# A change to a kernel

A Trainium2 kernel in Tile. Each change is traced through the code before it is run; then its result is given, and at the end why.

## The inputs

From the reference program:

~~~python
D_MODEL = 1024
BATCH = 1
SEQ = 1024
DEPTH = 1
RET_HEADS = 4
RET_DK = 256
RET_DV = 512
RET_CHUNK = 128
RET_QK_W = RET_HEADS * RET_DK
RET_V_W = RET_HEADS * RET_DV
ATT_GROUPS = ((128, 1), (512, 4), (2048, 16))
N_ATT_GROUPS = len(ATT_GROUPS)
ATT_HEADS_PER_GROUP = 4
ATT_HEAD_DIM = 128
ATT_GROUP_W = ATT_HEADS_PER_GROUP * ATT_HEAD_DIM
N_ATT_HEADS = N_ATT_GROUPS * ATT_HEADS_PER_GROUP
REL_BUCKETS = 32
REL_MAX_DIST = 2048
D_FF = 4 * D_MODEL
N_BRANCHES = 2
RMS_EPS = 1e-6
GN_EPS = 1e-5
ROPE_BASE = 10000.0
IN_SIZES = ([RET_QK_W, RET_QK_W, RET_V_W, RET_V_W]
            + [ATT_GROUP_W] * (3 * N_ATT_GROUPS)
            + [D_MODEL] * N_BRANCHES)
IN_COLS = sum(IN_SIZES)
IN_OFFSETS = [sum(IN_SIZES[:i + 1]) for i in range(len(IN_SIZES) - 1)]
kernel_name = "hybrid_retention_dilated_attn_block"
_drawn_inputs = setup_inputs
def setup_inputs(seed: int = 0) -> dict:
    key = jax.random.key(seed)
    ks = jax.random.split(key, 18)
    nrm = jax.random.normal
    f32 = jnp.float32
    return {
        "x": nrm(ks[0], (BATCH, SEQ, D_MODEL), f32),
        "c": nrm(ks[1], (BATCH, D_MODEL), f32),
        "w_ada": nrm(ks[2], (DEPTH, D_MODEL, 6 * D_MODEL), f32) * D_MODEL ** -0.5,
        "b_ada": nrm(ks[3], (DEPTH, 6 * D_MODEL), f32) * 0.02,
        "norm1_g": 1.0 + 0.02 * nrm(ks[4], (DEPTH, D_MODEL), f32),
        "w_in": nrm(ks[5], (DEPTH, D_MODEL, IN_COLS), f32) * D_MODEL ** -0.5,
        "rel_bias": nrm(ks[6], (REL_BUCKETS, N_ATT_HEADS), f32) * 0.5,
        "ret_gn_g": 1.0 + 0.02 * nrm(ks[7], (DEPTH, RET_V_W), f32),
        "ret_gn_b": 0.02 * nrm(ks[8], (DEPTH, RET_V_W), f32),
        "w_ret_out": nrm(ks[9], (DEPTH, RET_V_W, D_MODEL), f32) * RET_V_W ** -0.5,
        "w_att_out": nrm(ks[10], (DEPTH, ATT_GROUP_W, D_MODEL), f32) * ATT_GROUP_W ** -0.5,
        "w_o": nrm(ks[11], (DEPTH, D_MODEL, D_MODEL), f32) * D_MODEL ** -0.5,
        "norm2_g": 1.0 + 0.02 * nrm(ks[12], (DEPTH, D_MODEL), f32),
        "w_ff1": nrm(ks[13], (DEPTH, D_MODEL, D_FF), f32) * D_MODEL ** -0.5,
        "w_ff2": nrm(ks[14], (DEPTH, D_FF, D_MODEL), f32) * D_FF ** -0.5,
        "norm_f_g": 1.0 + 0.02 * nrm(ks[15], (D_MODEL,), f32),
    }
def setup_inputs(seed=0):
    import zlib
    import numpy as np
    out = dict(_drawn_inputs(seed))
    spreads = {}
    factors = {'norm1_g': 5.291,
     'ret_gn_g': 21.418,
     'ret_gn_b': 21.525,
     'norm2_g': 13.749,
     'norm_f_g': 21.063,
     'rel_bias': 14.762}
    for name, (base, spread) in spreads.items():
        noise = np.random.default_rng([zlib.crc32(name.encode()), seed]).standard_normal(out[name].shape)
        drawn = base * np.exp(spread * noise) if base else spread * noise
        out[name] = __import__('jax').numpy.asarray(drawn.astype(out[name].dtype))
    for name, factor in factors.items():
        out[name] = (out[name] * factor).astype(out[name].dtype)
    return out
~~~

## The kernel

This version passes the check below. Parts that the changes do not touch are left out, as marked.

~~~python
import math
from contextlib import ExitStack
import numpy as np
import concourse.bass as bass
import concourse.tile as tile
from concourse import mybir
from concourse._compat import with_exitstack
F32 = mybir.dt.float32
F32R = mybir.dt.float32r
AF = mybir.ActivationFunctionType
ALU = mybir.AluOpType
AX = mybir.AxisListType
P = 128
D = 1024
S = 1024
NK = D // P
H = 4
C = 128
NC = S // C
DV = 512
DFF = 4096
NEG = -1e30
RMS_EPS = 1e-6
GN_EPS = 1e-5
QSCALE = 128 ** -0.5
GROUPS = ((128, 1), (512, 4), (2048, 16))
GAMMA = [1.0 - 2.0 ** (-5.0 - h) for h in range(H)]
CS_ID = 0
CS_KDEC = 128
CS_QD = 132
CS_QD2 = 136
CS_ONE = 140
CS_MH = 141
CS_W = 149
VC_N1 = 0
VC_N2 = 8
VC_NF = 16
VC_BADA = 24
VC_GNG = 72
VC_GNB = 88
VC_W = 104
class Steps:
    def __init__(self, nc, pool, depth):
        self.nc, self.pool, self.depth = nc, pool, depth
        self.steps = []
    def add(self, body, loads=(), manual=False):
        self.steps.append((list(loads), body, manual))
    def run(self, pre):
        nc = self.nc
        flat = [ld for loads, _, _ in self.steps for ld in loads]
        raws = {}
        state = {"issued": 0, "used": 0, "hold": len(flat)}
        def issue(hold=None):
            state["hold"] = hold or state["hold"]
            while state["issued"] < min(state["hold"], state["used"] + self.depth):
                i = state["issued"]
                raw = self.pool.tile([P, 1024], F32, tag="raw", name=f"raw{i}")
                nc.sync.dma_start(raw, flat[i][0])
                raws[i] = raw
                state["issued"] += 1
        results = [[] for _ in self.steps]
        def prepare(s, room):
            if s >= len(self.steps):
                return
            loads = self.steps[s][0]
            while len(results[s]) < len(loads):
                prep = loads[len(results[s])][1]
                if getattr(prep, "weight", False):
                    if room == 0:
                        return
                    room -= 1
                results[s].append(prep(raws.pop(state["used"])))
                state["used"] += 1
                issue()
        pre(issue, lambda room: prepare(0, room), len(flat))
        for s, (loads, body, manual) in enumerate(self.steps):
            prepare(s, len(loads))
            mine = sum(getattr(p, "weight", False) for _, p in loads)
            args = [r for r in results[s] if r is not None]
            if manual:
                body(lambda room=3 - mine: prepare(s + 1, room), *args)
            else:
                prepare(s + 1, 3 - max(mine, 1))
                body(*args)
@with_exitstack
def block_kernel(ctx, tc, io, stop=None, dbg=None):
    nc = tc.nc
    ctx.enter_context(tc.manual_schedule())
    def fv(t):
        return t.bitcast(F32)
    dram = ctx.enter_context(tc.tile_pool(name="dram", bufs=1, space=bass.MemoryType.DRAM))
    cst = ctx.enter_context(tc.tile_pool(name="cst", bufs=1))
    wraw = ctx.enter_context(tc.tile_pool(name="wraw", bufs=3))
    whl = ctx.enter_context(tc.tile_pool(name="whl", bufs=3))
    psum = ctx.enter_context(tc.tile_pool(name="psum", bufs=2, space=bass.MemoryType.PSUM))
    def ps_mm(name):
        return psum.tile([P, 2, 512], F32, tag="mm", bufs=2, name=name)
    def ps_s(name, shape=(P, 512)):
        return psum.tile(list(shape), F32, tag="s", bufs=4, name=name)
    vec = cst.tile([P, VC_W], F32, name="vec")
    ct = cst.tile([P, CS_W], F32, name="ct")
    mods = cst.tile([P, 48], F32, name="mods")
    a1 = cst.tile([P, NK], F32, name="a1")
    a2 = cst.tile([P, NK], F32, name="a2")
    ident = ct[:, CS_ID:CS_ID + P]
    ones = ct[:, CS_ONE:CS_ONE + 1]
    mhalf = ct[:, CS_MH:CS_MH + 8]
    SH1, SC1, G1, SH2, SC2, G2 = (8 * i for i in range(6))
    steps = Steps(nc, wraw, 3)
    def split_w(raw):
        hi = whl.tile([P, 1024], F32R, tag="wh", name=raw.name + "h")
        lo = whl.tile([P, 1024], F32R, tag="wl", name=raw.name + "l")
        nc.scalar.copy(hi, raw)
        nc.vector.tensor_sub(lo, raw, fv(hi))
        return hi, lo
    split_w.weight = True
    def mm3(outs, w, xs, first, last):
        wh, wl = w
        for o, (xh, xl) in zip(outs, xs):
            nc.tensor.matmul(o, wl, xh, start=first, stop=False)
        for o, (xh, xl) in zip(outs, xs):
            nc.tensor.matmul(o, wh, xl, start=False, stop=False)
        for o, (xh, xl) in zip(outs, xs):
            nc.tensor.matmul(o, wh, xh, start=False, stop=last)
    def wk(w, k):
        return w[0][:, k * P:(k + 1) * P], w[1][:, k * P:(k + 1) * P]
    r0 = ExitStack()
    right0 = r0.enter_context(tc.tile_pool(name="right0", bufs=1, side="right"))
    cb = right0.tile([P, 1024], F32, name="cb")
    hpool_ctx = ExitStack()
    hpool = hpool_ctx.enter_context(tc.tile_pool(name="hpool", bufs=1))
    hh = [hpool.tile([P, S], F32R, name=f"hh{k}") for k in range(NK)]
    hl = [hpool.tile([P, S], F32R, name=f"hl{k}") for k in range(NK)]
    def halves(h, l):
        return [(h[:, :512], l[:, :512]), (h[:, 512:], l[:, 512:])]
    hx = [halves(hh[k], hl[k]) for k in range(NK)]
    decay = right0.tile([P, H * C], F32, name="decay")
    cs = right0.tile([P, 2, S], F32, name="cossin")
    st_ctx = ExitStack()
    spool = st_ctx.enter_context(tc.tile_pool(name="spool", bufs=1))
    xt = [spool.tile([P, S], F32, name=f"xt{k}") for k in range(NK)]
    rb1 = spool.tile([P, S], F32, name="rb1")
    bias_d = [[dram.tile([P, 384], F32, name=f"biasd{g}_{a}") for a in range(4)] for g in range(3)]
    early = []
    def early_mod():
        i = len(early)
        if i < 16:
            t = spool.tile([P, 1024], F32, tag="em", bufs=9, name=f"em{i}")
            nc.sync.dma_start(t, io["w_ada"][(SC1, SH1)[i % 2] + i // 2])
            early.append(t)
    def rstd_rows(acc, name, pool):
        nb = acc.shape[1] // P
        ss = ps_s(name + "ss")
        for b in range(nb):
            nc.tensor.matmul(ss[:, b:b + 1], acc[:, b * P:(b + 1) * P], ones, start=True, stop=True)
        rs = pool.tile([P, 8], F32, tag="rs", bufs=2, name=name + "rs")
        nc.vector.tensor_scalar(rs[:, :nb], ss[:, :nb], 1.0 / D, RMS_EPS, op0=ALU.mult, op1=ALU.add)
        nc.gpsimd.tensor_tensor(rs[:, :nb], rs[:, :nb], mhalf[:, :nb], op=ALU.pow)
        return rs
    def rstd_bcast(rs, b0, nb, name):
        rb = ps_s(name + "rb")
        for b in range(nb):
            nc.tensor.matmul(rb[:, b * P:(b + 1) * P], rs[:, b0 + b:b0 + b + 1].to_broadcast([P, P]),
                             ident, start=True, stop=True)
        return rb[:, :nb * P]
    bs1 = spool.tile([P, NK], F32, name="bs1")
    rel = spool.tile([P, 12], F32, name="rel")
    onehot = spool.tile([P, 3 * 384], F32, name="onehot")
    rows = spool.tile([P, 12, 384], F32, name="rows")
    crow = spool.tile([P, S], F32, tag="sq", bufs=2, name="crow")[:1]
    orow = spool.tile([P, S], F32, tag="sq", bufs=2, name="orow")[:1, :P]
    acc1 = spool.tile([P, S], F32, name="acc1")
    first = {}
    def startup(issue, prepare, n_loads):
        first["release"] = lambda: issue(n_loads)
        nc.vector.memset(rel, 0.0)
        nc.vector.memset(rel[32:33], 1.0)
        nc.vector.memset(orow, 1.0)
        nc.gpsimd.memset(onehot, 0.0)
        nc.sync.dma_start(crow, io["c"])
        nc.sync.dma_start(rel[:32], io["rel_bias"])
        for k in range(NK):
            nc.sync.dma_start(xt[k], io["xT"][k])
            if k == 2:
                nc.sync.dma_start(onehot[:33], io["onehot"])
        nc.sync.dma_start(ct, io["cst"])
        issue(1)
        early_mod()
        early_mod()
        nc.sync.dma_start(vec, io["vec"])
        issue(2)
        early_mod()
        early_mod()
        issue(3)
        for _ in range(5):
            early_mod()
        pc = ps_mm("pc")
        for j in range(2):
            nc.tensor.matmul(pc[:, j, :], orow, crow[:, j * 512:(j + 1) * 512], start=True, stop=True)
        nc.scalar.activation(cb, pc.rearrange("p a b -> p (a b)"), AF.Silu)
        for k in range(NK):
            for j in ((slice(0, S),) if k < NK - 1 else (slice(0, 512), slice(512, S))):
                if k == 0:
                    nc.scalar.activation(acc1, xt[k], AF.Square)
                else:
                    sq = spool.tile([P, S], F32, tag="sq", bufs=2, name=f"sq{k}")
                    nc.scalar.activation(sq[:, j], xt[k][:, j], AF.Square)
                    nc.vector.tensor_add(acc1[:, j], acc1[:, j], sq[:, j])
            copies, products = (((), ()), ((), ()), ((), (0, 1, 2)), ((0,), (3,)), ((1, 2), (4, 5)),
                                ((3, 4), (6, 7)), ((5, 6), (8,)), ((7, 8), (9,)))[k]
            for i in copies:
                bias_copy(i)
            for i in products:
                bias_row(i)
        rs = [rstd_rows(acc1[:, j * 512:(j + 1) * 512], f"n1{j}", spool) for j in range(2)]
        bias_copy(9)
        prepare(1)
        mod1(0)
        nc.vector.tensor_scalar_add(bs1, vec[:, VC_BADA + SC1:VC_BADA + SC1 + NK], 1.0)
        prepare(1)
        mod1_mul(1)
        for j in range(2):
            nc.scalar.copy(rb1[:, j * 512:(j + 1) * 512], rstd_bcast(rs[j], 0, 4, f"n1{j}"))
        for i in (10, 11):
            bias_row(i)
        h1_scale(0)
        first["low"]()
        h1_low(0)
        mod1_sum(1)
    def bias_row(i):
        first[i] = ps_s(f"pb{i}")
        nc.tensor.matmul(first[i][:, :384], rel[:, i:i + 1].to_broadcast([P, P]),
                         onehot[:, (i // 4) * 384:(i // 4 + 1) * 384], start=True, stop=True)
    def bias_copy(i):
        nc.scalar.copy(rows[:, i, :], first.pop(i)[:, :384])
    def mod1_mul(k):
        for i in (SC1 + k, SH1 + k) if k < NK else ():
            t = early[2 * k + (i < SC1)]
            if k == 0 or i >= SC1 and k not in (3, 5, 7):
                nc.vector.scalar_tensor_tensor(t, t, 1.0, cb, op0=ALU.mult, op1=ALU.mult, accum_out=mods[:, i:i + 1])
            else:
                nc.gpsimd.tensor_mul(t, t, cb)
                first["sum", k] = first.get(("sum", k), []) + [(t, i)]
    def mod1_sum(k, n=2):
        while n > 0 and first.get(("sum", k)):
            n -= 1
            t, i = first["sum", k].pop(0)
            nc.scalar.activation(t, t, AF.Identity, accum_out=mods[:, i:i + 1])
    def mod1(k):
        mod1_mul(k)
        mod1_sum(k)
    def mod_prep(i):
        def prep(raw):
            nc.vector.scalar_tensor_tensor(raw, raw, 1.0, cb, op0=ALU.mult, op1=ALU.mult,
                                           accum_out=mods[:, i:i + 1])
            nc.vector.tensor_add(mods[:, i:i + 1], mods[:, i:i + 1], vec[:, VC_BADA + i:VC_BADA + i + 1])
        return prep
    def mod_load(i):
        return io["w_ada"][i], mod_prep(i)
    def h1_scale(k):
        sh = mods[:, SH1 + k:SH1 + k + 1]
        nc.vector.tensor_add(sh, sh, vec[:, VC_BADA + SH1 + k:VC_BADA + SH1 + k + 1])
        nc.vector.scalar_tensor_tensor(a1[:, k:k + 1], mods[:, SC1 + k:SC1 + k + 1], bs1[:, k:k + 1],
                                       vec[:, VC_N1 + k:VC_N1 + k + 1], op0=ALU.add, op1=ALU.mult)
        t = xt[k]
        nc.vector.scalar_tensor_tensor(t, t, a1[:, k:k + 1], rb1, op0=ALU.mult, op1=ALU.mult)
        nc.scalar.activation(hh[k], t, AF.Identity, bias=sh)
    def h1_low(k):
        nc.vector.scalar_tensor_tensor(hl[k], xt[k], mods[:, SH1 + k:SH1 + k + 1], fv(hh[k]),
                                       op0=ALU.add, op1=ALU.subtract)
    def proj_mm(ps, w, ks=range(NK)):
        outs = ps if isinstance(ps, list) else [ps[:, 0, :], ps[:, 1, :]]
        for k in ks:
            mm3(outs, wk(w, k), hx[k], k == 0, k == NK - 1)
    def proj_gen(ps, w):
        for k in range(NK):
            proj_mm(ps, w, [k])
            yield
    def at(gen, n, call):
        for i, _ in enumerate(gen):
            if i == n:
                call()
            yield
    def drain(gen):
        for _ in gen:
            pass
    def weave(main, n, fill, m, lag=0, rest=True):
        done = 0
        for i, _ in enumerate(main):
            while i >= lag and done * (n - lag) < (i + 1 - lag) * m:
                next(fill, None)
                done += 1
        if rest:
            drain(fill)
    ret_ctx = ExitStack()
    R = {}
    def open_ret():
        st_ctx.close()
        R["p"] = ret_ctx.enter_context(tc.tile_pool(name="ret", bufs=1, reuse_waits="tile"))
        R["state"] = R["p"].tile([P, 2, DV], F32, name="state")
        R["sh"] = R["p"].tile([P, 2, DV], F32R, name="stateh")
        R["sl"] = R["p"].tile([P, 2, DV], F32R, name="statel")
    def etile(name, dt=F32):
        return R["p"].tile([P, 1024], dt, tag="E", bufs=8, name=name)
    def vtile(name, dt=F32):
        return R["p"].tile([P, 1024], dt, tag="V", bufs=8, name=name)
    u_d = [dram.tile([P, S], F32, name=f"u{i}") for i in range(16)]
    hd = {}
    def new_head(h):
        hd.clear()
        hd["qk"] = R["p"].tile([P, 4, S], F32, tag="qk", name=f"qk{h}")
    def flat(ps):
        return ps.rearrange("p a b -> p (a b)")
    def rot1(h, i, ps, t=slice(0, S)):
        qk = hd["qk"]
        v = flat(ps) if t == slice(0, S) else ps
        nc.vector.tensor_mul(qk[:, 2 * i, t], v, cs[:, 0, t])
        nc.vector.tensor_mul(qk[:, 2 * i + 1, t], v, cs[:, 1, t])
    def rot2(h, i, ps):
        qk = hd["qk"]
        t3, t4 = vtile(f"t3_{h}{i}"), vtile(f"t4_{h}{i}")
        nc.vector.tensor_mul(t3, flat(ps), cs[:, 1, :])
        nc.vector.tensor_mul(t4, flat(ps), cs[:, 0, :])
        nc.gpsimd.tensor_sub(qk[:, 2 * i, :], qk[:, 2 * i, :], t3)
        nc.gpsimd.tensor_add(qk[:, 2 * i + 1, :], qk[:, 2 * i + 1, :], t4)
    def wv_prep(raw):
        hi, lo = etile(raw.name + "vh", F32R), etile(raw.name + "vl", F32R)
        nc.scalar.copy(hi, raw)
        nc.vector.tensor_sub(lo, raw, fv(hi))
        return hi, lo
    def jit_qk(h, c):
        p = R["p"]
        src = hd["qk"][:, :, c * C:(c + 1) * C]
        t = p.tile([P, 2, 4, C], F32R, tag="j", bufs=2, name=f"j{h}{c}")
        nc.scalar.copy(t[:, 0], src)
        nc.gpsimd.tensor_sub(t[:, 1], src, fv(t[:, 0]))
        hd["j", c] = t
    def s_kt(h, c):
# ... lines 339 to 341 left out
        for i in range(2):
            nc.tensor.matmul(ps[:, :2 * C], t[:, 0, 2 + i, :], t[:, :, i, :], start=i == 0, stop=False,
                             skip_group_check=True)
            nc.tensor.matmul(ps[:, :C], t[:, 1, 2 + i, :], t[:, 0, i, :], start=False, stop=i == 1,
                             skip_group_check=True)
        pk = ps_s(f"kT{h}{c}", (P, 2, P)) if c < NC - 1 else None
        if pk is not None:
            for i in range(2):
                nc.tensor.transpose(pk[:, i, :], hd["qk"][:, 2 + i, c * C:(c + 1) * C], ident)
        sm = p.tile([P, C], F32, tag="sm", bufs=1, name=f"sm{h}{c}")
        smh = p.tile([P, C], F32R, tag="smh", bufs=2, name=f"smh{h}{c}")
        sml = p.tile([P, C], F32R, tag="sml", bufs=2, name=f"sml{h}{c}")
# ... lines 354 to 359 left out
        if pk is not None:
            kd = ct[:, CS_KDEC + h:CS_KDEC + h + 1]
            kh = p.tile([P, 2, P], F32R, tag="kh", bufs=1, name=f"kh{h}{c}")
            kl = p.tile([P, 2, P], F32R, tag="kl", bufs=1, name=f"kl{h}{c}")
# ... lines 364 to 366 left out
    def v_proj(h, wv):
# ... lines 368 to 374 left out
        for c in range(NC):
            ps = ps_s(f"v{h}{c}")
            tok = slice(c * C, (c + 1) * C)
            for k in range(NK):
                w = wv[k // 2]
                ws = slice((k % 2) * 512, (k % 2) * 512 + 512)
                nc.tensor.matmul(ps, hl[k][:, tok], w[0][:, ws], start=k == 0, stop=False)
                nc.tensor.matmul(ps, hh[k][:, tok], w[1][:, ws], start=False, stop=False)
                nc.tensor.matmul(ps, hh[k][:, tok], w[0][:, ws], start=False, stop=k == NK - 1)
            nc.scalar.copy(vh[c], ps)
            nc.vector.tensor_sub(vl[c], ps, fv(vh[c]))
# ... lines 386 to 389 left out
        hd["on"] = [etile(f"on{h}{e}") for e in range(4)]
    def on_T(h, c):
        po = ps_s(f"oT{h}{c}", (P, 4, P))
        on = hd["o", c]
        for e in range(4):
            nc.tensor.transpose(po[:, e, :], on[:, e * P:(e + 1) * P], ident)
        for e in range(4):
            nc.scalar.copy(hd["on"][e][:, c * C:(c + 1) * C], po[:, e, :])
    def u_final(h):
        for e in range(4):
            i = h * 4 + e
            t = hd["on"][e]
            nc.scalar.activation(t, t, AF.Identity, scale=vec[:, VC_GNG + i:VC_GNG + i + 1],
                                 bias=vec[:, VC_GNB + i:VC_GNB + i + 1])
            (nc.gpsimd if e % 2 == 0 else nc.vector).tensor_mul(t, t, hd["srg"][e])
            nc.sync.dma_start(u_d[i], t)
    def chunk(h, c, ahead, w=None):
# ... lines 407 to 416 left out
        if c < NC - 1:
            kh, kl = hd["k", c]
            for i in range(2):
                kv = ps_s(f"kv{h}{c}{i}")
                mm3([kv], (kh[:, i, :], kl[:, i, :]), [(vh, vl)], True, True)
                kvs.append(kv)
        proj_mm(hd["rgp"], hd["rgw"], ks[:2])
# ... lines 424 to 433 left out
        if c > 0:
            t = hd["j", c]
            for i in range(2):
                mm3([po], (t[:, 0, i, :], t[:, 1, i, :]), [(sh[:, i, :], sl[:, i, :])], i == 0, False)
        mm3([po], hd["s", c], [(vh, vl)], c == 0, True)
        if c < NC - 1:
            for i in range(2):
# ... lines 441 to 447 left out
        bn = p.tile([P, 6], F32, tag="bn", bufs=2, name=f"bn{h}{c}")
        ba = p.tile([P, 2], F32, tag="ba", bufs=2, name=f"ba{h}{c}")
        gr = p.tile([P, 1], F32, tag="gr", bufs=2, name=f"gr{h}{c}")
# ... lines 451 to 455 left out
        on = p.tile([P, DV], F32, tag="on", bufs=1, name=f"onm{h}{c}")
# ... lines 457 to 460 left out
    def head_tail(h):
        on_T(h, NC - 1)
        u_final(h)
    def wsplit(ap):
        return ap, split_w
# ... lines 466 to 508 left out
    def early_split(raw):
        hi = whl.tile([P, 1024], F32R, tag="wh", name=raw.name + "h")
        lo = whl.tile([P, 1024], F32R, tag="wl", name=raw.name + "l")
        nc.scalar.copy(hi, raw)
        first["w"] = hi, lo
        first["low"] = lambda: nc.vector.tensor_sub(lo, raw, fv(hi))
        return hi, lo
    early_split.weight = True
    def step_third(w):
        open_ret()
        new_head(0)
        rot1(0, 0, first["ps"][0])
        rot2(0, 0, first["ps"][1])
        for j, ps in enumerate(first["ps"][2]):
            rot1(0, 1, ps, slice(512 * j, 512 * j + 512))
    steps.add(step_first, [wsplit(io["w_rq"][0]), (io["w_rq"][1], early_split)], manual=True)
    steps.add(step_third, [(io["w_rk"][0], early_split)])
    def qk_step(h, which, i):
        def body(w):
            ps = ps_mm(f"qkp{h}{which}{i}")
            if which == 0 and i == 0:
                proj_mm(ps, w, range(0, 4))
                on_T(h - 1, NC - 1)
                proj_mm(ps, w, range(4, 8))
                u_final(h - 1)
                new_head(h)
            else:
                proj_mm(ps, w)
            (rot1, rot2)[i](h, which, ps)
# ... lines 538 to 540 left out
    def run_v(h):
        def body(*ws):
            v_proj(h, ws)
        return body
    for h in range(H):
        for which in range(2):
            for i in range(2):
                if h == 0 and (which, i) != (1, 1):
                    continue
                src = io["w_rq"] if which == 0 else io["w_rk"]
                steps.add(qk_step(h, which, i), [wsplit(src[2 * h + i])])
        steps.add(run_v(h), [(io["w_rv"][4 * h + j], wv_prep) for j in range(4)])
        for c in range(NC):
            steps.add((lambda h, c: lambda ahead, *w: chunk(h, c, ahead, *w))(h, c),
                      ([wsplit(io["w_rg"][4 * h + c // 2])] if c % 2 == 0 else []) + [mod_load(later_mods[8 * h + c])],
                      manual=True)
    A = {}
    att_ctx = ExitStack()
    right_ctx = ExitStack()
    def open_att():
        ret_ctx.close()
        r0.close()
        A["r1"] = right_ctx.enter_context(tc.tile_pool(name="right1", bufs=1, side="right", reuse_waits="tile"))
        A["p"] = att_ctx.enter_context(tc.tile_pool(name="att", bufs=1, reuse_waits="tile"))
    def ring(name, dt=F32R):
        return A["p"].tile([P, 1024], dt, tag="ring", bufs=8, name=name)
    GW = (1920, 1536, 1024)
    def pslice(g, t, blk):
        if g == 0:
            return (t[:, 0:128], 1) if blk == 0 else (t[:, 128 + 256 * (blk - 1):128 + 256 * blk], 2)
        if g == 1:
            r, n = blk // 2, blk % 2
            return (t[:, 384 * r:384 * r + 128], 1) if n == 0 else (t[:, 384 * r + 128:384 * r + 384], 2)
        return t[:, 128 * blk:128 * (blk + 1)], 1
    def tok(g, blk):
        if g == 0:
            return slice(128 * blk, 128 * blk + 128)
        if g == 1:
            r, n = blk // 2, blk % 2
            return slice(512 * n + r, 512 * n + r + 509, 4)
        return slice(blk, blk + 1017, 8)
    def keys(g, blk):
        if g == 0 and blk > 0:
            return slice(128 * (blk - 1), 128 * (blk + 1))
        if g == 1 and blk % 2 == 1:
            return slice(blk // 2, blk // 2 + 1021, 4)
        return tok(g, blk)
    SB = {
# ... lines 589 to 592 left out
    def bias_load(pair):
        bt = A["p"].tile([P, 1280], F32, tag="bias", name=f"bias{pair}")
# ... lines 595 to 606 left out
    def bias_of(g, a, full):
        bt = A["bias"]
        if g < 2:
            b = bt[:, 512 * g + 256 * a:512 * g + 256 * a + 256]
            return b if full else b[:, 128:256]
        return bt[:, 1024 + 128 * a:1024 + 128 * a + 128]
    def att_q(pair, g, a, w, ps, is_q):
        t = "q" if is_q else "k"
        hi, lo = ring(f"{t}h{pair}{g}{a}"), ring(f"{t}l{pair}{g}{a}")
        if is_q:
            nc.scalar.mul(hi, flat(ps), QSCALE)
            nc.vector.scalar_tensor_tensor(lo, flat(ps), QSCALE, fv(hi), op0=ALU.mult, op1=ALU.subtract)
        else:
            nc.scalar.copy(hi, flat(ps))
            nc.vector.tensor_sub(lo, flat(ps), fv(hi))
        A[t, g, a] = (hi, lo)
    def scores_gen(pair, g, a):
        p = A["p"]
        (qh, ql), (kh, kl) = A["q", g, a], A["k", g, a]
        t = p.tile([P, GW[g]], F32, tag=f"P{g}", bufs=2, name=f"P{pair}{g}{a}")
        A["P", g, a] = t
        for bank in SB[g]:
# ... lines 629 to 631 left out
            for blk in bank:
                n = pslice(g, t, blk)[1] * 128
                mm3([ps[:, col:col + n]], (qh[:, tok(g, blk)], ql[:, tok(g, blk)]),
                    [(kh[:, keys(g, blk)], kl[:, keys(g, blk)])], True, True)
                cols.append((col, n))
                col += n
            n = cols[0][1]
            if all(x[1] == n for x in cols):
                if g == 0:
                    b0 = bank[0]
                    out = t[:, 128 + 256 * (b0 - 1):128 + 256 * (b0 + 1)].rearrange("p (b x) -> p b x", b=2)
                elif g == 1:
                    r0_, o = bank[0] // 2, 128 * (bank[0] % 2)
                    out = t.rearrange("p (r x) -> p r x", r=4)[:, r0_:r0_ + len(bank), o:o + n]
                else:
                    out = t[:, 128 * bank[0]:128 * (bank[0] + 4)].rearrange("p (b x) -> p b x", b=4)
                nb = len(bank)
                nc.vector.tensor_add(out, ps[:, :col].rearrange("p (b x) -> p b x", b=nb),
                                     bias_of(g, a, n == 256)[:, None, :].to_broadcast([P, nb, n]))
# ... lines 651 to 654 left out
    def scores_end(pair, g, a):
        p, t, st = A["p"], A["P", g, a], A["st"]
        if g == 0:
            nc.vector.reduce_max(st[:, g, 0:1, a], t[:, 0:128], axis=AX.X)
            nc.vector.reduce_max(st[:, g, 1:8, a], t[:, 128:].rearrange("p (b x) -> p b x", b=7), axis=AX.X)
        elif g == 1:
            tv = t.rearrange("p (r x) -> p r x", r=4)
            sv = st[:, g].rearrange("p (r n) x -> p r n x", n=2)
# ... lines 663 to 666 left out
        ng = p.tile([P, 8], F32, tag="ng", bufs=2, name=f"ng{pair}{g}{a}")
# ... lines 668 to 671 left out
    def v_half(pair, g, j, w):
        ps = ps_mm(f"va{pair}{g}{j}")
        A["vps", g, j] = ps
        for half in range(2):
            for b in range(4):
                tk = tok(g, 4 * j + b)
                o = ps[:, b // 2, (b % 2) * 256:(b % 2) * 256 + 256]
                for k in range(4 * half, 4 * half + 4):
                    ws = slice((k % 4) * 256, (k % 4) * 256 + 256)
                    wh, wl = w[half][0][:, ws], w[half][1][:, ws]
                    nc.tensor.matmul(o, hl[k][:, tk], wh, start=k == 0 and b % 2 == 0, stop=False, skip_group_check=True)
                    nc.tensor.matmul(o, hh[k][:, tk], wl, start=False, stop=False, skip_group_check=True)
                    nc.tensor.matmul(o, hh[k][:, tk], wh, start=False, stop=k == NK - 1, skip_group_check=True)
                yield
    def v_out(pair, g, j):
        if g == 0:
            hi, lo = (A["r1"].tile([P, S], F32R, tag="att", bufs=8, name=f"{n}{pair}{g}{j}") for n in ("vh", "vl"))
        else:
            hi, lo = ring(f"vh{pair}{g}{j}"), ring(f"vl{pair}{g}{j}")
        ps = A["vps", g, j]
        for i in range(2):
            cs = slice(512 * i, 512 * i + 512)
            nc.scalar.copy(hi[:, cs], ps[:, i, :])
            nc.vector.tensor_sub(lo[:, cs], ps[:, i, :], fv(hi[:, cs]))
        A["v", g, j] = (hi, lo)
    def vblk(g, blk, a, i):
        t = A["v", g, blk // 4][i]
        o = (blk % 4) * 256 + a * 128
        return t[:, o:o + 128]
    def natural(t, g, x):
        if g == 0:
            ap = [[x, P], [P * x, 8], [1, x]]
        elif g == 1:
            ap = [[4 * x, P], [x, 4], [512 * x, 2], [1, x]]
        else:
            ap = [[8 * x, P], [x, 8], [1, x]]
        return bass.AP(tensor=t.tensor, offset=t.offset, ap=ap)
    def blocks(t, g):
        return t.rearrange("p (r n) x -> p r n x", n=2) if g == 1 else t
    def stats_out(pair, g):
        if g == 1:
            A["stn"] = A["p"].tile([P, 3, 8, 4], F32, tag="stn", name=f"stn{pair}")
        d = dram.tile([S, 4], F32, name=f"std{pair}{g}")
        nc.sync.dma_start(natural(d, g, 4), blocks(A["st"][:, g], g))
        nc.sync.dma_start(A["stn"][:, g], natural(d, 0, 4))
    def weights(pair):
        p, st = A["p"], A["st"]
        stn = [st[:, 0], A["stn"][:, 1], A["stn"][:, 2]]
        mx = p.tile([P, 8, 2], F32, tag="mx", name=f"mx{pair}")
        wt = p.tile([P, 3, 8, 2], F32, tag="wt", name=f"wt{pair}")
        pr = p.tile([P, 3, 8, 2], F32, tag="pr", name=f"pr{pair}")
        sm = p.tile([P, 8, 2], F32, tag="ssum", name=f"ssum{pair}")
        wg = p.tile([P, 2, 8, 2], F32, tag="wg", name=f"wg{pair}")
# ... lines 725 to 737 left out
        for g in (1, 2):
            d = dram.tile([S, 2], F32, name=f"wtd{pair}{g}")
# ... lines 740 to 742 left out
    def pscale(g, a):
        t, w = A["P", g, a], A["w", g]
        for blk in range(8):
            v = pslice(g, t, blk)[0]
            if a == 0:
                nc.vector.tensor_scalar_mul(v, v, w[:, blk, a:a + 1])
            else:
                nc.scalar.mul(v, v, w[:, blk, a:a + 1])
        A["scaled", g, a] = True
    PT = {
        0: [[(0, 0, 0), (1, 0, 0), (1, 1, 1), (2, 0, 1)], [(2, 1, 2), (3, 0, 2), (3, 1, 3), (4, 0, 3)],
# ... lines 754 to 757 left out
    def pv_tr(pair, g, a, bank):
        p, t = A["p"], A["P", g, a]
        pt = ps_s(f"pt{pair}{g}{a}{bank[0]}")
        for i, (q, half, k) in enumerate(bank):
            nc.tensor.transpose(pt[:, i * 128:(i + 1) * 128], pslice(g, t, q)[0][:, half * 128:half * 128 + 128], ident)
        n = len(bank) * 128
        ph = p.tile([P, 512], F32R, tag="pth", bufs=3, name=f"pth{pair}{g}{a}{bank[0]}")
        pl = p.tile([P, 512], F32R, tag="ptl", bufs=3, name=f"ptl{pair}{g}{a}{bank[0]}")
        nc.scalar.copy(ph[:, :n], pt[:, :n])
        nc.vector.tensor_sub(pl[:, :n], pt[:, :n], fv(ph[:, :n]))
        return ph, pl
    def pv_mm(g, a, bank, pt, acc, seen):
# ... lines 770 to 776 left out
        for i, q, k, n in runs:
# ... lines 778 to 782 left out
            seen.add(bk)
            nc.tensor.matmul(o, v[1], ph[:, cs], start=first, stop=False, skip_group_check=True)
            nc.tensor.matmul(o, v[0], pl[:, cs], start=False, stop=False, skip_group_check=True)
            nc.tensor.matmul(o, v[0], ph[:, cs], start=False, stop=True, skip_group_check=True)
    def pv_end(pair, g, a, acc):
        f = flat(acc)
# ... lines 789 to 795 left out
        if g == 2:
            h = 2 * pair + a
            ah = A["r1"].tile([P, S], F32R, tag="att", bufs=8, name=f"ah{h}")
            al = A["r1"].tile([P, S], F32R, tag="att", bufs=8, name=f"al{h}")
# ... lines 800 to 802 left out
    def pv(pair, *groups):
# ... lines 804 to 806 left out
        def mm(g, a, bank, pt):
            if (g, a) not in accs:
                accs[g, a] = (ps_mm(f"pv{pair}{g}{a}"), set())
            pv_mm(g, a, bank, pt, *accs[g, a])
            if bank is PT[g][-1]:
                pv_end(pair, g, a, accs[g, a][0])
                return True
            return False
        for g in groups:
            for a in range(2):
                assert ("scaled", g, a) in A
                del A["scaled", g, a]
        for item in items:
            queue.append((*item, pv_tr(pair, *item)))
            yield item is items[2]
            if len(queue) == 3:
                yield mm(*queue.pop(0))
        for item in queue:
            yield mm(*item)
    def weave_pv(main, n, pair, *groups):
        parts, waits = sum(4 * len(PT[g]) for g in groups), 2 * len(groups) + 1
        heavy = max(1.0, (parts - waits) / max(1, n - waits))
        total = parts + waits * (heavy - 1)
        done = share = 0
        for wait in pv(pair, *groups):
            share += heavy if wait else 1
            while done * total < share * n:
                next(main, None)
                done += 1
        drain(main)
    combos = [(g, a) for g in range(3) for a in range(2)]
    def att_step(pair, i, is_q):
        g, a = combos[i]
        def body(*args):
            w = args[-1]
            ps = ps_mm(f"aq{pair}{i}{is_q}")
            gen = proj_gen(ps, w)
            if i == 0 and pair == 0 and is_q:
                for _ in range(4):
                    next(gen)
                on_T(H - 1, NC - 1)
                drain(gen)
                u_final(H - 1)
                open_att()
            elif i == 0 and pair == 1:
                gg = 1 if is_q else 2
                weave_pv(at(gen, 5, args[0]), NK - 1, 0, gg)
            elif i > 0 and is_q:
                last = combos[i - 1]
                weave(gen, NK, scores_gen(pair, *last), len(SB[last[0]]), lag=2)
            else:
                drain(gen)
            if i == 0 and is_q:
                A["st"] = A["p"].tile([P, 3, 8, 4], F32, tag="st", name=f"st{pair}")
                bias_load(pair)
            if i > 0 and not is_q:
                scores_end(pair, *combos[i - 1])
                if combos[i - 1] == (1, 1):
                    stats_out(pair, 1)
            att_q(pair, g, a, w, ps, is_q)
        return body
    def v_step(pair, g):
        def body(ahead, w0, w1):
            w = (w0, w1)
            h0, h1 = v_half(pair, g, 0, w), v_half(pair, g, 1, w)
            h1 = at(h1, 4, lambda: ahead(1))
            if g < 2:
                ahead(1)
            if g == 0:
                weave(h0, 8, scores_gen(pair, *combos[-1]), len(SB[2]), lag=4)
                scores_end(pair, *combos[-1])
                stats_out(pair, 2)
                v_out(pair, g, 0)
                drain(h1)
            elif g == 1:
                drain(at(h0, 5, lambda: weights(pair)))
                v_out(pair, g, 0)
                drain(h1)
                for a in range(2):
                    pscale(0, a)
            else:
                def both():
                    yield from h0
                    v_out(pair, g, 0)
                    for _ in range(4):
                        yield
                    yield from h1
                main = both()
                for i in range(4):
                    main = at(main, 12 + i, (lambda i: lambda: pscale(1 + i // 2, i % 2))(i))
                for _ in range(3):
                    next(main)
                weave_pv(main, 16, pair, 0)
            v_out(pair, g, 1)
        return body
    for pair in range(2):
        for i, (g, a) in enumerate(combos):
            for is_q, src in ((True, io["w_aq"]), (False, io["w_ak"])):
                steps.add(att_step(pair, i, is_q), [wsplit(src[g * 4 + 2 * pair + a])], manual=i == 0 and pair == 1)
        for g in range(3):
            j = (g * 2 + pair) * 2
            steps.add(v_step(pair, g), [wsplit(io["w_av"][j]), wsplit(io["w_av"][j + 1])], manual=True)
    G = {}
    gate_ctx = ExitStack()
    mh_ctx = ExitStack()
    def gate_step(b, i):
        def body(*args):
            w = args[-1]
            ps = ps_mm(f"gate{b}{i}")
            if b == 0 and i == 0:
                weave_pv(at(proj_gen(ps, w), 5, args[0]), NK - 1, 1, 1, 2)
                att_ctx.close()
                G["p"] = gate_ctx.enter_context(
                    tc.tile_pool(name="gates", bufs=1, side="right", reuse_waits="tile"))
            else:
                proj_mm(ps, w)
            t = G["p"].tile([P, S], F32, tag=f"g{b}", bufs=8, name=f"g{b}{i}")
            nc.scalar.activation(t, flat(ps), AF.Sigmoid)
            G[b, i] = t
            if b == 1 and i == 7:
                open_mh()
        return body
    for b in range(2):
        for i in range(8):
            steps.add(gate_step(b, i), [wsplit(io["w_gate"][8 * b + i])], manual=b == 0 and i == 0)
    def open_mh():
        hpool_ctx.close()
        G["mh"] = mh_ctx.enter_context(tc.tile_pool(name="mh", bufs=1, reuse_waits="tile"))
        nc.vector.scalar_tensor_tensor(a2, mods[:, SC2:SC2 + NK], 1.0, vec[:, VC_N2:VC_N2 + NK],
                                       op0=ALU.add, op1=ALU.mult)
        G["mp"] = mh_ctx.enter_context(tc.tile_pool(name="mp", bufs=1, reuse_waits="tile"))
    def mh(name):
        return G["mh"].tile([P, 512], F32R, tag="mh", bufs=32, name=name)
    def u_prep(h, e):
        def prep(raw):
            if h % 2 == 0:
                r = []
                for j in range(2):
                    s = raw[:, 512 * j:512 * j + 512]
                    hi, lo = mh(f"uh{h}{e}{j}"), mh(f"ul{h}{e}{j}")
                    nc.scalar.copy(hi, s)
                    nc.vector.tensor_sub(lo, s, fv(hi))
                    r.append((hi, lo))
            else:
                hi = A["r1"].tile([P, S], F32R, tag="att", bufs=8, name=f"uh{h}{e}")
                lo = A["r1"].tile([P, S], F32R, tag="att", bufs=8, name=f"ul{h}{e}")
                nc.scalar.copy(hi, raw)
                nc.vector.tensor_sub(lo, raw, fv(hi))
                r = halves(hi, lo)
            G["u", h, e] = r
        return prep
    def k4_mm(ps, w, f, xs):
        for k in range(4):
            mm3([ps[:, 0, :], ps[:, 1, :]], wk(w, 4 * f + k), xs[k], k == 0, k == 3)
    def att_out_step(j):
        def body(w):
            xs = [halves(*A["att", h]) for h in range(4)]
            for f in range(2):
                ps = ps_mm(f"ao{j}{f}")
                k4_mm(ps, w, f, xs)
                m = G[1, 2 * j + f]
                nc.vector.tensor_mul(m, m, flat(ps))
        return body
    def ret_out_step(h, j):
        def body(w):
            xs = [G["u", h, e] for e in range(4)]
            for f in range(2):
                i = 2 * j + f
                ps = ps_mm(f"ro{h}{j}{f}")
                k4_mm(ps, w, f, xs)
                m, sg = G[1, i], G[0, i]
                t = G["mp"].tile([P, S], F32, tag="rl", bufs=2, name=f"rt{h}{i}")
                nc.vector.tensor_mul(t, flat(ps), sg)
                (nc.vector if h == H - 1 else nc.gpsimd).tensor_add(m, m, t)
                if h == H - 1:
                    r = []
                    for hf in range(2):
                        s = m[:, 512 * hf:512 * hf + 512]
                        hi, lo = mh(f"mh{i}{hf}"), mh(f"ml{i}{hf}")
                        nc.scalar.copy(hi, s)
                        nc.vector.tensor_sub(lo, s, fv(hi))
                        r.append((hi, lo))
                    G["m", i] = r
            if h == H - 1 and j > 0:
                x1_load(2 * j - 2)
                x1_load(2 * j - 1)
        return body
    behind = []
    for j in range(4):
        steps.add(att_out_step(j), [wsplit(io["w_att_out"][j])] + behind)
        behind = [(u_d[j], u_prep(0, j))]
    for h in range(H):
        for j in range(4):
            steps.add(ret_out_step(h, j), [wsplit(io["w_ret_out"][4 * h + j])] + behind)
            behind = [(u_d[4 * (h + 1) + j], u_prep(h + 1, j))] if h + 1 < H else []
    def x1_load(f):
        t = G["p"].tile([P, S], F32, tag="g0", bufs=8, name=f"x1_{f}")
        nc.sync.dma_start(t, io["xT"][f])
        G["x1", f] = t
    def norm_acc(x, f, key, pool):
        n = x.shape[1]
        if f == 0:
            acc = pool.tile([P, 512], F32, tag="nacc", bufs=2, name=f"acc{key}")[:, :n]
            nc.scalar.activation(acc, x, AF.Square)
            G["acc", key] = acc
        else:
            sq = pool.tile([P, 512], F32, tag="nsq", bufs=2, name=f"sq{key}{f}")[:, :n]
            nc.scalar.activation(sq, x, AF.Square)
            (nc.vector if f == 7 else nc.gpsimd).tensor_add(G["acc", key], G["acc", key], sq)
    def wo_step(hf, f):
        def body(w):
            if hf == 0 and f == 0:
                x1_load(6)
                x1_load(7)
            hs = slice(512 * hf, 512 * hf + 512)
            ps = ps_s(f"wo{hf}{f}")
            for k in range(NK):
                mm3([ps], wk(w, k), [G["m", k][hf]], k == 0, k == NK - 1)
            if hf == 1 and f == 2:
                G["rs"] = rstd_rows(G["acc", "n20"], "n20", G["mp"])
            if hf == 1 and f == 3:
                G["rb"] = rstd_bcast(G["rs"], 0, 4, "n20")
            x = G["x1", f][:, hs]
            nc.vector.scalar_tensor_tensor(x, ps, mods[:, G1 + f:G1 + f + 1], x, op0=ALU.mult, op1=ALU.add)
            norm_acc(x, f, f"n2{hf}", G["mp"])
            if hf == 1 and f >= 3:
                h2_tiles(0, ((0, 1), (2, 3), (4, 5), (6,), (7,))[f - 3])
        return body
    def h2_tiles(hf, ks):
        hs = slice(512 * hf, 512 * hf + 512)
        def low():
            k, t, hi, lo = G.pop("h2low")
            nc.vector.scalar_tensor_tensor(lo, t, mods[:, SH2 + k:SH2 + k + 1], fv(hi), op0=ALU.add, op1=ALU.subtract)
        for k in ks:
            t = G["mp"].tile([P, 512], F32, tag="h2t", bufs=2, name=f"h2t{hf}{k}")
# ... lines 1042 to 1050 left out
    for hf in range(2):
        for f in range(8):
            steps.add(wo_step(hf, f), [wsplit(io["w_o"][f])])
    M = {}
    def relu2(ps, dst, name):
        n = dst[0].shape[1]
        r = G["mp"].tile([P, 1024], F32, tag="rl", bufs=2, name=name)
        v = r[:, :n]
        nc.scalar.activation(v, ps, AF.Relu)
        nc.gpsimd.tensor_mul(v, v, v)
        nc.scalar.copy(dst[0], v)
        nc.vector.tensor_sub(dst[1], v, fv(dst[0]))
    def a_tile(t):
        pool, tag = ((A["r1"], "att"), (G["p"], "g1"))[t % 2]
        hi = pool.tile([P, S], F32R, tag=tag, bufs=8, name=f"a{t}h")
        lo = pool.tile([P, S], F32R, tag=tag, bufs=8, name=f"a{t}l")
        M["a", t] = (hi, lo)
        return hi, lo
    def ff1_half(t, hf, w):
        ps = ps_s(f"f1{t}{hf}")
        for k in range(NK):
            mm3([ps], wk(w, k), [G["h2", hf, k]], k == 0, k == NK - 1)
        hs = slice(512 * hf, 512 * hf + 512)
        hi, lo = M["a", t]
        relu2(ps, (hi[:, hs], lo[:, hs]), f"rl{t}{hf}")
# ... lines 1076 to 1093 left out
    def ff1(t):
        def body(w):
            ps = ps_mm(f"f1{t}")
            for k in range(NK):
                mm3([ps[:, 0, :], ps[:, 1, :]], wk(w, k), [G["h2", 0, k], G["h2", 1, k]], k == 0, k == NK - 1)
            relu2(flat(ps), a_tile(t), f"rl{t}")
        return body
    def ff2(c, j):
        def body(w):
            xs = [halves(*M["a", 4 * c + k]) for k in range(4)]
            for f in range(2):
                i = 2 * j + f
                ps = ps_mm(f"f2{c}{i}")
                k4_mm(ps, w, f, xs)
                x = G["x1", i]
                nc.vector.scalar_tensor_tensor(x, flat(ps), mods[:, G2 + i:G2 + i + 1], x, op0=ALU.mult, op1=ALU.add)
        return body
    RUNS = ((0, 512), (512, 256), (768, 256))
    WL = {}
    def last_prep(j):
        def prep(raw):
            for f in range(2):
                src = raw[:, 512 * f:512 * f + 512]
                hi, lo = mh(f"wlh{j}{f}"), mh(f"wll{j}{f}")
                nc.scalar.copy(hi, src)
                nc.vector.tensor_sub(lo, src, fv(hi))
                WL[2 * j + f] = (hi, lo)
        return prep
# ... lines 1122 to 1124 left out
        def body():
            for i in (2 * j, 2 * j + 1):
                ps = ps_s(f"f2l{r}{i}")[:, :n]
                for k in range(4):
                    hi, lo = M["a", nff - 4 + k]
                    mm3([ps], wk(WL[i], k), [(hi[:, hs], lo[:, hs])], k == 0, k == 3)
                x = G["x1", i][:, hs]
                nc.vector.scalar_tensor_tensor(x, ps, mods[:, G2 + i:G2 + i + 1], x, op0=ALU.mult, op1=ALU.add)
                norm_acc(x, i, f"nf{r}", G["mp"])
            if r > 0 and j == 0:
                fin_rows(r - 1)
            if r > 0 and j == 1:
                fin_bcast(r - 1)
                fin_out(r - 1, (0, 1))
            if r > 0 and j == 2:
                fin_out(r - 1, (2, 3, 4, 5) if r == 2 else (2, 3, 4))
            if r == 1 and j == 3:
                fin_out(r - 1, (5,))
            if r == 2 and j == 0:
                fin_out(0, (6, 7))
            if r == 2 and j == 3:
                fin_rows(2)
                fin_out(1, (6, 7))
                fin_bcast(2)
                fin_out(2, range(8))
        return body
    def fin_rows(r):
        G["rs", r] = rstd_rows(G["acc", f"nf{r}"], f"nf{r}", G["mp"])
    def fin_bcast(r):
        G["rb", r] = rstd_bcast(G["rs", r], 0, RUNS[r][1] // P, f"nf{r}")
    def fin_out(r, tiles):
        t0, n = RUNS[r]
        hs = slice(t0, t0 + n)
        for i in tiles:
            if i % 2 == 0:
                G["fo", r] = staging(r, i)
            o = G["fo", r]
            nc.vector.scalar_tensor_tensor(o[:, i % 2, :], G["x1", i][:, hs], vec[:, VC_NF + i:VC_NF + i + 1],
                                           G["rb", r], op0=ALU.mult, op1=ALU.mult)
            if i % 2 == 1:
                nc.sync.dma_start(io["out"][i - 1:i + 1].rearrange("f p t -> p f t")[:, :, hs], o)
    def staging(r, i):
        n = RUNS[r][1]
        if n == 512:
            t = G["mp"].tile([P, 1024], F32, tag="rl", bufs=2, name=f"out{r}{i}")
        else:
            t = G["mh"].tile([P, 512], F32, tag="mh", bufs=32, name=f"out{r}{i}")
        return t.rearrange("p (f t) -> p f t", f=2)
    nff = DFF // P
    steps.add(ff1_first, [wsplit(io["w_ff1"][t]) for t in range(3)], manual=True)
    steps.add(ff1(3), [wsplit(io["w_ff1"][3])])
    for c in range(7):
        seq = [(1, 4), (2, 0), (2, 1), (2, 2), (2, 3), (1, 5), (1, 6), (1, 7)]
        if c == 6:
            seq = [(1, 4), (2, 0), (2, 1), (1, 5), (1, 6), (1, 7), (2, 2), (2, 3)]
        for kind, i in seq:
            if kind == 1:
                steps.add(ff1(4 * c + i), [wsplit(io["w_ff1"][4 * c + i])])
            else:
                steps.add(ff2(c, i), [wsplit(io["w_ff2"][4 * c + i])])
    for r in range(3):
        for j in range(4):
            steps.add(ff2_last(r, j), [(io["w_ff2"][28 + j], last_prep(j))] if r == 0 else [])
    steps.run(startup)
    mh_ctx.close()
    gate_ctx.close()
    right_ctx.close()
def _cols(w):
    k, n = w.shape
    return np.ascontiguousarray(w.reshape(k // P, P, n // P, P).transpose(2, 1, 0, 3)).reshape(n // P, P, -1)
def _k4(w):
    k = w.shape[0]
    t = w.reshape(k // 512, 4, P, 4, 2, P).transpose(0, 3, 2, 4, 1, 5)
    return np.ascontiguousarray(t).reshape(k // 512 * 4, P, 1024)
def _vcols(w, width):
    n = w.shape[1] // width
    kk = 1024 // width
    t = w.reshape(NK // kk, kk, P, n, width).transpose(3, 0, 2, 1, 4)
    return np.ascontiguousarray(t).reshape(n * (NK // kk), P, 1024)
def _vec(v):
    return np.asarray(v).reshape(-1, P).T
# ... lines 1206 to 1224 left out
    def bucket(d):
        large = 16 + (np.log(np.maximum(d, 1).astype(f) / f(16)) / f(math.log(2048 / 16)) * f(16)).astype(np.int32)
        return np.where(d < 16, d, np.minimum(large, 31))
# ... lines 1228 to 1238 left out
def pack(x, c, w_ada, b_ada, norm1_g, w_in, rel_bias, ret_gn_g, ret_gn_b,
         w_ret_out, w_att_out, w_o, norm2_g, w_ff1, w_ff2, norm_f_g):
    A = np.asarray
# ... lines 1242 to 1267 left out
def kernel(**inputs):
    import concourse.bacc as _bacc
    from concourse.bass_utils import run_bass_kernel_spmd as _run
    packed = pack(**inputs)
    nc = _bacc.Bacc("TRN2", target_bir_lowering=False, num_devices=1, dynamic_dma_scratch_size=1024)
    arrays, io = {}, {}
    for name, a in packed.items():
        arrays[f"in_{name}_dram"] = a
        io[name] = nc.dram_tensor(f"in_{name}_dram", a.shape, mybir.dt.from_np(a.dtype), kind="ExternalInput").ap()
    io["out"] = nc.dram_tensor("out_0_dram", (NK, P, S), F32, kind="ExternalOutput").ap()
    with tile.TileContext(nc) as tc:
        block_kernel(tc, io)
    r = _run(nc, [arrays], core_ids=[0])
    out = r.results[0]["out_0_dram"].reshape(D, S)
    return np.ascontiguousarray(out.T).reshape(1, S, D)
~~~

## The check

Each version is built for the chip and then run in the instruction-level simulator with its race detector on. The run must end, and the outputs must be finite and agree with the reference within bounds. A version can fail by a data race, a semaphore race, a deadlock, NaN or inf, wrong values, a read of memory that it has not written, or a refusal by the build. The simulator fills memory that was never written with NaN and refuses most reads of bytes that still belong to an earlier tile. Tile gives a tile its slot at its first write; tiles of one tag take their slots in the order in which the code first writes them, while other ready work may be reordered; a deadlock over slots is found when the kernel is built.

## Change 1, to the kernel above

~~~diff
--- before.py
+++ after.py
@@ -59,7 +59,9 @@
                 raws[i] = raw
                 state["issued"] += 1
         results = [[] for _ in self.steps]
-        def prepare(s, room):
+        def weights_of(s):
+            return sum(getattr(p, "weight", False) for _, p in self.steps[s][0])
+        def prepare(s, room, only=False):
             if s >= len(self.steps):
                 return
             loads = self.steps[s][0]
@@ -69,18 +71,27 @@
                     if room == 0:
                         return
                     room -= 1
+                elif only:
+                    return
                 results[s].append(prep(raws.pop(state["used"])))
                 state["used"] += 1
                 issue()
         pre(issue, lambda room: prepare(0, room), len(flat))
         for s, (loads, body, manual) in enumerate(self.steps):
             prepare(s, len(loads))
-            mine = sum(getattr(p, "weight", False) for _, p in loads)
+            mine = weights_of(s)
             args = [r for r in results[s] if r is not None]
             if manual:
                 body(lambda room=3 - mine: prepare(s + 1, room), *args)
             else:
-                prepare(s + 1, 3 - max(mine, 1))
+                room = 3 - max(mine, 1)
+                for t in (s + 1, s + 2):
+                    if t < len(self.steps) and room > 0:
+                        done = sum(getattr(p, "weight", False) for _, p in self.steps[t][0][:len(results[t])])
+                        prepare(t, room - done, t == s + 2)
+                        room -= weights_of(t)
+                        if len(results[t]) < len(self.steps[t][0]):
+                            break
                 body(*args)
 @with_exitstack
 def block_kernel(ctx, tc, io, stop=None, dbg=None):
~~~

### Trace

1. The diff, in order.
 - `weights_of(s)` is new: the count of a step's loads whose prep has `weight`.
 - `prepare` gains `only`: with it set, the first load without `weight` ends the call. It touches `results`, `raws`, tag `raw` (3 slots), and tags `wh`/`wl` (3 slots each).
 - `mine = weights_of(s)` replaces the same sum inline.
 - The non-manual branch now prepares step s+1 and then weights of s+2, with `room` reduced by what is already prepared. No kernel body, PSUM tile, shape or DRAM index changes.

2. Do loads stay in flat order? `results[s].append(prep(raws.pop(state["used"])))` pairs a prep with the next raw by number only, so preparing s+2 while s+1 is incomplete would give a prep the wrong bytes. After s+1, `if len(results[t]) < len(self.steps[t][0]): break` leaves the loop. A partial s+2 is resumed by its own `len(results[s])`, and no s+3 is attempted. At the next step, s+2 becomes s+1 and is finished first. The order holds.

3. Does the raw exist when popped? `issue()` after each prep keeps `issued` at min(hold, used + 3). The holds 1, 2 and 3 apply in startup; step_first is manual and keeps its old path. The release call is not in the printed lines (step_first is left out), but no new look-ahead precedes step_first's body. Slot i+3 of `raw` is written only after the split of raw i is emitted, so three slots suffice.

4. How many `wh`/`wl` tiles live at once? A middle run of one-weight steps (gate, wo, ff1): at step s, s is prepared and s+1 has done=1. `room` = 3 - 1 = 2; `prepare(s+1, 1)` makes nothing; room becomes 1; `prepare(s+2, 1, True)` makes one tile. Live: s, s+1, s+2, three slots. The new tile takes the slot of s-1, whose body is already emitted. So its ACT copy and DVE subtract wait on PE instructions that stand earlier in program order.

5. Does any weight outlive its step's body? `hd["rgw"]` does: a chunk with even c loads it, and the next chunk has no weight. In the last pair, chunk 6 loads it and chunk 7's printed `proj_mm(hd["rgp"], hd["rgw"], ks[:2])` uses it; the rest of chunk is left out. Chunk 7 prepares qk(h+1,0,0) at most. Then the qk(0,0) step prepares qk(0,1) and qk(1,0) before its own body, so the third tile takes the slot of chunk 6's weight. That body is `proj_mm`, `on_T`, `proj_mm`, `u_final`, `new_head`, then a rot: none reads `rgw`. After head 3 the same holds for the first att_step: `on_T`, `u_final`, `open_att`, `bias_load`, `att_q`. `att_q` receives `w` without using it. `first["w"]` belongs to step_first and step_third; at step_third s+1 is qk(0,1,1), and s+2 is run_v, whose first load is no weight, so the set is the old one.

6. Can `wv_prep` or another non-weight prep run before its pool opens? At qk(h,1,0), s+2 is run_v: `elif only: return` fires on the first load. At qk(h,1,1), s+1 is run_v with four wv_preps, as before: eight `E` tiles in the same order. Then room is still 2, and s+2 is chunk 0: its split_w is made, and `mod_prep` stops the call. At run_v, chunk 0 has done=1, `prepare(chunk0, 1)` does the mod_prep, and chunk 1 offers only a mod load, so nothing is done. Non-weight preps therefore keep their former step.

7. The u preps: at gate(1,7) s+1 is att_out(0) with one weight, and s+2 is att_out(1), `[wsplit] + behind`. Its weight is split; `u_prep(0,0)` stops. That matters, since `open_mh` creates `G["mh"]` in gate(1,7)'s body, after the look-ahead. At att_out(0) the u_prep runs with the pool open, as before. The raw DMA from `u_d` is now issued a little sooner; its last writer is `u_final(H - 1)` in the first att_step, dozens of steps before. The `att` tag used by odd heads keeps its order too. The last `ff2_last` steps have only `last_prep` or no loads, so s+2 adds nothing.

8. Can `room - done` go negative, which `if room == 0` would not catch? Two-weight v_step(pair, 0): att q(2,1) has room 2, spends 1 on att k(2,1), and makes one v weight. At att k(2,1), done=1 and `prepare(v, 1)` makes the second; room = 0 ends the loop. Live: 1 + 2 = 3. Three-weight ff1_first: wo(1,6) makes one of three; wo(1,7) has done=1 and `prepare(ff1_first, 1)` makes the second; room = 2 - 3 = -1, and `room > 0` and the break both stop. The third is made at the start of ff1_first, when the slot of wo(1,7) is past its body. In general a look-ahead fill at s leaves done no larger than the next room for these steps. No negative call arises.

9. Manual steps pass `room` without subtracting what is done: could a manual step s find s+1 already prepared? That needs a non-manual s-1 reaching s+1. run_v reaches chunk 1, with no weights; att k(2,1) stops at room 0 before v_step 1; wo(1,7) breaks at ff1_first. Gate(0,0) and the pair-1 att steps at i=0 follow manual steps. So every `ahead` starts from the state it had before; the hidden call in ff1_first meets an empty s+1.

10. Deadlock on in-order queues: the added early ACT, DVE and sync instructions wait only on splits, matmuls and raw reads already emitted, by steps 4 and 5. The Trainium skill describes ACT and DVE as strict FIFO, so an early copy stalls later work until step s-1's matmuls end; those stand ahead of everything stalled. PE step s-1 depends on ACT and DVE work emitted before the copy. No cycle closes.

11. Operands and space: the same `split_w` instructions on the same tile shapes and pools, so no new operand, bank or byte is used. Names come from `raw.name`, unique per load. Local `weights_of` does not shadow anything, and `t`, `done`, `room` in `run` are plain loop values, while the manual lambda takes its own `room` default at once.

12. Weighing: no fault was met. The riskiest new access is the third live `wh`/`wl` pair written before body s; it is closed by `room -= weights_of(t)` with `room - done`, and by chunk weights not being read in the following head's first body. The remaining doubt lies in hidden lines of chunk. The forecast is that the build finds no slot cycle and the results are those of the kernel above.

Verdict before the run: it passes the check (chance of passing: 93 in 100).

### Result

The version passed the check.

## Why change 1 passed

A near version deadlocked:

~~~text
DeadlockException: Deadlock detected!
Tile raw187_12449h_12498 (needed by I-12500, InstTensorCopy from kernel.py::119) is waiting for a slot of tag 'wh' of pool 'whl' (bufs=3); all of that tag's slots are held by raw184_12304h_12445, raw185_12355h_12486, raw186_12402h_12492.
Tile raw190_12502 (needed by I-12503, InstDMACopy from kernel.py::58) is waiting for a slot of tag 'raw' of pool 'wraw' (bufs=3); all of that tag's slots are held by raw187_12449, raw188_12490, raw189_12496.
If the tiles on a line above must be live at the same time, raise bufs= for their tag or give some of them another tag.
  line 1284, in kernel: with tile.TileContext(nc) as tc:
~~~

From that version to this one:

~~~diff
--- before.py
+++ after.py
@@ -85,7 +85,12 @@
                 body(lambda room=3 - mine: prepare(s + 1, room), *args)
             else:
-                prepare(s + 1, 3 - max(mine, 1))
-                if s + 2 < len(self.steps) and len(results[s + 1]) == len(self.steps[s + 1][0]):
-                    prepare(s + 2, 3 - max(mine, 1) - weights_of(s + 1), True)
+                room = 3 - max(mine, 1)
+                for t in (s + 1, s + 2):
+                    if t < len(self.steps) and room > 0:
+                        done = sum(getattr(p, "weight", False) for _, p in self.steps[t][0][:len(results[t])])
+                        prepare(t, room - done, t == s + 2)
+                        room -= weights_of(t)
+                        if len(results[t]) < len(self.steps[t][0]):
+                            break
                 body(*args)
 @with_exitstack
~~~

The weakest place is the three-weight step `ff1_first`, whose splits fill all three `wh` slots. At wo(1,6) one of its weights is made early. At wo(1,7) the passing code has `done` = 1 and calls `prepare(t, room - done, ...)` with 2 - 1 = 1, so two of three exist. Then `room -= weights_of(t)` gives -1, and the break leaves the loop.

The near version passed room 2 without subtracting `done`, so all three were made. Its completeness test then held, and it called `prepare(s + 2, ...)` with 3 - 1 - 3 = -1. `if room == 0` does not catch a negative, so ff1(3)'s weight was split too.

The message fits. Counting the printed loads, the wo weights end at raw183. So raw184, raw185 and raw186 are `ff1_first`'s three, holding every `wh` slot, and raw187 is ff1(3). Its copy stands before wo(1,7)'s body. Likely ScalarE's in-order queue then holds that body's work, which `ff1_first`'s matmuls need before any slot is freed; the message does not name that link. The rule, from code and message: a look-ahead whose splits stand before the step's body should stop at zero or below, after counting weights already made, unless `bufs=` is raised.

On a chip. No chip run of this version is shown, and a pass in the simulator leaves that open.

The trace in hindsight. The forecast was right. Step 8 decided it: it asked whether `room - done` can go negative past `if room == 0`, and followed `ff1_first` to two of three weights and room -1; the near version deadlocked at that same step, where its budget for `prepare(s + 2, ...)` went to -1.

Step 2 is false in "s+2 becomes s+1 and is finished first": at wo(1,7) `ff1_first` gets only two of its three weights, and the break keeps the order.

Step 9 rested on left-out lines of `ff1_first` for "the hidden call", and step 5 partly on those of `chunk`; the pass settles both doubts for the simulator.

To carry over. When a prefetch loop gains a second look-ahead step, subtract what is already prepared from the slot budget. Test the budget at the step with the most weights, where an `== 0` stop lets a negative budget through.
